# A change to a kernel

A Trainium2 kernel in raw Bass. Each change is traced through the code before it is run; then its result is given, and at the end why.

## The inputs

From the reference program:

~~~python
D_MODEL = 1024
BATCH = 1
SEQ = 512
DEPTH = 1
DEC_BATCH = 1
DEC_SEQ = 32
PAST_LEN = 128
CHUNK = 64
N_HEADS = D_MODEL // 128
HEAD_DIM = 64
V_DIM = 2 * HEAD_DIM
QK_WIDTH = N_HEADS * 2 * HEAD_DIM
V_WIDTH = N_HEADS * V_DIM
ROT_DIM = HEAD_DIM // 4
ROPE_THETA = 500000.0
ATTN_SCALE = HEAD_DIM ** -0.5
Q_BLOCK = 128
POOL_WINDOWS = (2, 4, 8, 16)
N_POOL_GROUPS = 4
POOL_WIDTH = D_MODEL // 2
POOL_GROUP_DIM = POOL_WIDTH // N_POOL_GROUPS
POOL_BUF = max(POOL_WINDOWS) - 1
N_EXPERT_GROUPS = 4
EXPERTS_PER_GROUP = 4
N_EXPERTS = N_EXPERT_GROUPS * EXPERTS_PER_GROUP
EXPERT_TOP_K = 2
EXPERT_HIDDEN = D_MODEL // 2
IN_WIDTH = POOL_WIDTH + 2 * QK_WIDTH + V_WIDTH + 2 * D_MODEL
IN_SPLITS = (POOL_WIDTH, POOL_WIDTH + QK_WIDTH, POOL_WIDTH + 2 * QK_WIDTH, POOL_WIDTH + 2 * QK_WIDTH + V_WIDTH)
RMS_EPS = 1e-6
kernel_name = 'hybrid_pool_diffattn_hiermoe_stream_step'
~~~

The reference program's inputs, by name, type and shape:

~~~text
x_prompt: float32 [1, 512, 1024]
x_sample: float32 [1, 32, 1024]
cache_k: float32 [1, 1, 128, 8, 128]
cache_v: float32 [1, 1, 128, 8, 128]
state_pool: float32 [1, 1, 15, 512]
norm_mix_g: float32 [1, 1024]
w_in: float32 [1, 1024, 5632]
b_gate: float32 [1, 2048]
lambda_q1: float32 [1, 64]
lambda_k1: float32 [1, 64]
lambda_q2: float32 [1, 64]
lambda_k2: float32 [1, 64]
subln_g: float32 [1, 128]
pool_w: float32 [1, 4, 128, 128]
pool_scale: float32 [1, 512]
w_pool_branch: float32 [1, 512, 1024]
w_attn_branch: float32 [1, 1024, 1024]
w_out: float32 [1, 1024, 1024]
norm_ffn_g: float32 [1, 1024]
w_router_group: float32 [1, 1024, 4]
b_router_group: float32 [1, 4]
w_router_expert: float32 [1, 4, 1024, 4]
b_router_expert: float32 [1, 4, 4]
w_expert_gate: float32 [1, 16, 1024, 512]
w_expert_up: float32 [1, 16, 1024, 512]
w_expert_down: float32 [1, 16, 512, 1024]
final_norm_g: float32 [1024]
~~~

## The kernel

This version passes the check below. Parts that the changes do not touch are left out, as marked.

~~~python
import math
from contextlib import ExitStack
import concourse.bass as bass
import numpy as np
from concourse import mybir
F32 = mybir.dt.float32
F32R = mybir.dt.float32r
I32 = mybir.dt.int32
ALU = mybir.AluOpType
ACT = mybir.ActivationFunctionType
AX = mybir.AxisListType
P = 128
D = 1024
# ... lines 14 to 17 left out
NT = 5
LAST = P - DEC
HEADS, HD, CHUNK = 8, 64, 64
ORDER = (0, 1, 2, 4, 3)
# ... lines 22 to 27 left out
EXPERTS, EG, EPG, HID = 16, 4, 4, 512
Q0, GATE0 = POOLW, POOLW + 3 * D
NEG = -1e30
CLAMP, SQ_SCALE, MAP_SCALE = 2.0 ** 100, 2.0 ** -40, 2.0 ** -9
TILES_PER_EXPERT = -(-TOK // P)
ROWS = TILES_PER_EXPERT * EXPERTS
TILE_COLS = TILES_PER_EXPERT + 1
TAIL = 2
# ... lines 36 to 40 left out
RA, S, RM = 4, 4, 24
C_ID, C_COS, C_SIN, C_INV, C_TRI, C_ONE = 0, 128, 288, 448, 508, 636
C_IOTA, C_VAL, C_LIST, C_STEP, C_TILE, C_NONE, C_SLOT, C_W = (
    764, 780, 785, 795, 799, 805, 806, 934)
def constants():
    c = np.zeros((P, C_W), np.float32)
    c[:, C_ID:C_ID + P] = np.eye(P)
    pos = np.arange(NT * P).reshape(NT, P)
    pos[4] = np.concatenate([np.arange(SEQ - LAST, SEQ), PAST + np.arange(DEC)])
# ... lines 50 to 72 left out
def build(nc, a, o):
    base0 = nc.sbuf_base
    base0 = (base0 + 63) // 64 * 64
    K = 1024
    ends = [0]
    def at(name, off, shape, dt=F32):
        n = int(np.prod(shape[1:])) * 4
        ends[0] = max(ends[0], off + n)
        return nc.alloc_sbuf_tensor_at(name, shape, dt, offset=base0 + off)
    def region(off):
        pos = [off]
        def take(name, shape, dt=F32):
# ... lines 85 to 87 left out
        take.pos = pos
        return take
    with ExitStack() as ctx:
        sem = lambda n: ctx.enter_context(nc.semaphore(n))
# ... lines 92 to 95 left out
        cst = small("cst", [P, C_W])
# ... lines 97 to 105 left out
        rsx = small("rsx", [P, NT])
# ... lines 107 to 117 left out
        rb = small("rb", [P, EG + EXPERTS])
# ... lines 119 to 123 left out
        keep = small("keep", [P, NT])
# ... lines 125 to 128 left out
        HR = 58 * K + 64
# ... lines 130 to 169 left out
        slot_hot = at("slot_hot", r3.pos[0], [P, 2, NT, P], F32R)
# ... lines 171 to 176 left out
        oht = r3("oht", [P, 2, NT, EXPERTS])
# ... lines 178 to 187 left out
        gate = at("gate", 170 * K, [P, KD, TOK])
        rawA = at("rawA", 187 * K, [P, RA, SLOT])
        rawM = at("rawM", 99 * K, [P, RM, SLOT])
        r5 = region(195 * K)
        h2T = r5("h2T", [P, KD, P])
        lg = r5("lg", [P, NT, EG + EXPERTS])
        ra = [r5(f"ra{i}", [P, NT, EXPERTS]) for i in range(4)]
        chosen = r5("chosen", [P, 2, NT, EXPERTS])
        pk = r5("pk", [P, 2, NT])
        pj = r5("pj", [P, 2, NT])
        ge = r5("ge", [P, 2, NT, TILE_COLS])
# ... lines 199 to 209 stand in the diff
        sq15 = at("sq15", 167 * K, [P, D])
        gb = at("gb", 203 * K, [P, D])
        rot = at("rot", 203 * K, [P, 4, 160])
        fin = at("fin", 203 * K + 160, [P, NT, HEADS])
        clamped = at("clamped", 96 * K + 256, [P, NT, P])
        ckv = at("ckv", 203 * K + 3584, [P, 2, P])
        stt = at("stt", 116 * K, [16, POOLW])
        pst = at("pst", 203 * K, [P, 2, POOLW])
        assert ends[0] + base0 <= nc.sbuf_usable_end, (ends[0], base0, nc.sbuf_usable_end)
        ps = ctx.enter_context(nc.psum_tensor("ps", [P, 8, 512], F32))
        h2d = nc.dram_tensor("h2_rows", [TOK, D], F32, kind="Internal").ap()
        acc_rows = nc.dram_tensor("sum_rows", [TOK, D], F32, kind="Internal").ap()
        id_in, cst_in, w_small, rows_in = sem("id_in"), sem("cst_in"), sem("w_small"), [sem(f"rows_in{t}") for t in range(NT)]
        raw_in = [sem(f"raw_in{i}") for i in range(RA)]
        raw_h = [sem(f"raw_head{i}") for i in range(RA)]
        hi_done, lo_done, mm_done = sem("hi_done"), sem("lo_done"), sem("mm_done")
        dch, ach = sem("dve_chain"), sem("act_chain")
        ms_done, rt_done, xn_done, xt_mm, xt_hi, xt_lo = (sem(n) for n in (
            "ms_done", "root_done", "xn_done", "xt_mm", "xt_hi", "xt_lo"))
        st_in, st_mm, st_ev, pad_done = sem("state_in"), sem("state_mm"), sem("state_ev"), sem("pad_done")
        last_mm, ws_act, ws_dve, pool_done, dh_done, dl_done = (sem(n) for n in (
            "last_mm", "ws_act", "ws_dve", "pool_done", "pool_hi", "pool_lo"))
        out_done, lam_s, lam_e, lam_done = sem("out_done"), sem("lam_sums"), sem("lam_exp"), sem("lam_done")
        acc_mm, acc_ev, rope_done, vhi_done, vlo_done, ckv_in, kv_out = (sem(n) for n in (
            "acc_mm", "acc_ev", "rope_done", "vhi_done", "vlo_done", "ckv_in", "kv_out"))
        tr_mm, tr_hi, tr_lo, sc_mm, nb_done, exp_done, am_done, ta_mm, ath_done, atl_done, av_mm, av_ev = (
            sem(n) for n in ("tr_mm", "tr_hi", "tr_lo", "sc_mm", "nb_done", "exp_done", "am_done", "ta_mm",
                             "ath_done", "atl_done", "av_mm", "av_ev"))
        sq_done, cl_done, an_done, at_mm, at_hi, at_lo = sem("sq_done"), sem("clamp_done"), sem("an_done"), sem("at_mm"), sem("at_hi"), sem("at_lo")
        ab_sum, ab_hi, ab_lo, o_mm, o_ev = (sem(n) for n in (
            "ab_sum", "ab_hi", "ab_lo", "o_mm", "o_ev"))
        gb_in, h2_done, h2_mm, h2_ev, lg_mm, gd_done, ge_done, sel_done, pos_mm, hot_done, ls_mm, id_done, xg_clear = (
            sem(n) for n in ("gain_in", "h2_done", "h2_mm", "h2_ev", "lg_mm", "gd_done", "ge_done",
                             "sel_done", "pos_mm", "hot_done", "list_mm", "id_done", "xg_clear"))
        eps_done, warm_chain, dec_done = sem("eps_done"), sem("warm_chain"), sem("dec_done")
        cum_done, gb_mm, gb_ev, gate_done = sem("cum_done"), sem("gate_mm"), sem("gate_ev"), sem("gate_done")
        sp_go, pl_mm, pa_half, part_mm = sem("sp_go"), sem("pool_map"), sem("pool_branch_half"), sem("gate_part")
        m_raw = [sem(f"m_raw{i}") for i in range(RM)]
        m_hi, m_lo, m_mm, p_go, xg_mm, xg_hi, xg_lo = (sem(n) for n in (
            "m_hi", "m_lo", "m_mm", "pool_go", "xg_mm", "xg_hi", "xg_lo"))
        si_done, hid_done, hid_mm, hid_hi, hid_lo, y_ev = (sem(n) for n in (
            "silu_done", "hid_done", "hid_mm", "hid_hi", "hid_lo", "y_ev"))
        g_in = [sem(f"gather_in{i}") for i in range(2)]
        y_out = [sem(f"y_out{i}") for i in range(2)]
        Y0 = (3 * 16, 2 * 16)
        EXTRA = (ROWS - EXPERTS) // 2
        LAST_SQUARES = 3 * NT + 4
# ... lines 257 to 262 stand in the diff
        acc_in, wgt_done, lw_mm, lw_done = sem("acc_in"), sem("wgt_done"), sem("lw_mm"), sem("lw_done")
        y15_sum, rs15, y15_done = sem("last_sum"), sem("last_scale"), sem("last_done")
        g_ch, s_ch = sem("gather_copy"), sem("scatter_copy")
        id_m = cst[:, C_ID:C_ID + P]
        col = lambda t: slice(P * t, P * t + P) if t < 4 else slice(TOK - P, TOK)
        w_in = a["w_in"][0]
        def columns(w, c0, rows0, rows=4):
# ... lines 270 to 298 left out
        def keys_at(t):
            return slice(PLACE[t], PLACE[t] + (P * (t + 1) if t < 4 else 2 * P))
        FINAL = (4, 0, 1, 2, 3)
        AT_BANKS = (4, 6, 4, 6, 4)
        TOKEN_PARTS = (slice(0, 2 * P), slice(2 * P, TOK))
        LAST_TILE = ORDER[-1]
        HALVES = (slice(0, HD), slice(HD, P))
# ... lines 306 to 312 stand in the diff
                return 512 if n == jobs[MAP][2][0] else SLOT
            return WH if n < GB0 else SLOT
        def later_source(n):
            if n < AB0:
                m, q = divmod(n - GB0, 2)
                return columns(w_in, GATE0 + D + 256 * m, 4 * q)
            if n < O0:
# ... lines 320 to 344 left out
        def _(sp):
            xp, xs = a["x_prompt"][0], a["x_sample"][0]
            sp.dma_start(x[:, 0, :], xp[0:P]).then_inc(rows_in[0], 16)
            def load(n, src):
                if n >= RA:
                    sp.wait_ge(lo_done, n - RA + 1)
                sp.dma_start(raw_view(n, src), src).then_inc(raw_in[n % RA], 16)
# ... lines 352 to 359 left out
            sp.dma_start(cst[:, P:C_W], a["cst"][:, P:C_W]).then_inc(cst_in, 16)
# ... lines 361 to 366 left out
            sp.dma_start(wr[:, :, 0:EG], a["w_router_group"][0].rearrange("(k p) g -> p k g", p=P)).then_inc(w_small, 16)
# ... lines 368 to 371 left out
            sp.dma_start(rb[:, 0:EG], a["b_router_group"][0].partition_broadcast(P)).then_inc(w_small, 16)
            sp.dma_start(rb[:, EG:20], a["b_router_expert"][0].rearrange("g e -> (g e)").partition_broadcast(P)).then_inc(w_small, 16)
# ... lines 374 to 420 left out
            for n in range(GB0 + 4, O0):
                src = later_source(n)
                load(n, src)
            sp.wait_ge(an_done, 1)
            sp.dma_start(gb[:], a["norm_ffn_g"][0].partition_broadcast(P)).then_inc(gb_in, 16)
# ... lines 426 to 440 left out
            early = [4] + list(range(9, RM - 2))
# ... lines 442 to 458 left out
            sp.wait_ge(h2_done, NT)
            for par in range(2):
                sp.wait_ge(y_out[par], Y0[par])
# ... lines 462 to 464 left out
            sp.dma_start(gb[:], a["final_norm_g"].partition_broadcast(P)).then_inc(gb_in, 16)
# ... lines 466 to 474 left out
            more = sp.value_load(over[0:1, 0:1], min_val=0, max_val=1)
            with sp.If(more > 0):
                with sp.Fori(0, (ROWS - EXPERTS) // 2) as eh:
                    first = sp.snap((2 * eh) % EXPERTS)
# ... lines 479 to 483 left out
            sp.wait_ge(y_out[0], 16 * pairs + Y0[0])
# ... lines 485 to 494 left out
            sp.wait_ge(y_out[1], 16 * pairs + Y0[1] + 16)
        @block.gpsimd
        def _(pool):
# ... lines 498 to 506 left out
            def scatter(i, ip, par, c=None):
# ... lines 508 to 513 left out
                pool.wait_ge(y_out[1 - par], 16 * ip + Y0[1 - par] + 16 * par)
                pool.sem_inc(p_go, 1)
                pool.indirect_dma_start(acc_rows[:, :], bass.IndirectOffsetOnAxis(ap=ydn[:, par:par + 1], axis=0),
                                        yb[:, par, :], None, bounds_check=TOK - 1, oob_is_err=False,
                                        compute_op=ALU.add).then_inc(y_out[par], 16)
            pool.wait_ge(norm_row, 16)
            pool.partition_broadcast(gb[:], gb[0:1, :]).then_inc(gb_in, 16)
            for i, t in enumerate(ORDER):
# ... lines 522 to 527 stand in the diff
                else:
                    pool.dma_start(h2d[SEQ:TOK], hb[LAST:P, i % 2, :]).then_inc(y_out[i % 2], 16)
            pool.wait_ge(xg_clear, 1)
            for par in range(2):
                pool.wait_ge(y_out[par], Y0[par])
            pool.wait_ge(id_done, 1)
            for par in range(2):
# ... lines 535 to 537 left out
            more = pool.value_load(over[0:1, 0:1], min_val=0, max_val=1)
# ... lines 539 to 557 left out
            pool.wait_ge(y_out[0], 16 * ip + Y0[0] + 16)
# ... lines 559 to 571 left out
            pool.indirect_dma_start(o["y_prompt"][0], bass.IndirectOffsetOnAxis(ap=idi[:, ROWS - 1:ROWS], axis=0),
                                    yb[:, 0, :], None, bounds_check=SEQ - 1, oob_is_err=False).then_inc(y_out[1], 16)
            pool.indirect_dma_start(o["y_sample"][0], bass.IndirectOffsetOnAxis(ap=ids[:], axis=0),
                                    yb[:, 0, :], None, bounds_check=DEC - 1, oob_is_err=False).then_inc(y_out[1], 16)
# ... lines 576 to 578 left out
        def _(act):
            def hi(n, w=None):
# ... lines 581 to 595 left out
                nc.scalar.activation(split_slot(n)[0][:, 0:w], rawA[:, n % RA, 0:w], ACT.Copy).then_inc(hi_done, 1)
# ... lines 597 to 601 left out
            def root(rows, t, scratch, done, src=x):
                roots[0] += 1
                nc.scalar.activation(scratch, src[rows, t, :], ACT.Square, accum_out=rsx[rows, t:t + 1]).then_inc(ach, 1)
                act.wait_ge(ach, roots[0])
# ... lines 606 to 613 left out
            act.dma_start(gb[0:1, :], a["norm_mix_g"]).then_inc(norm_row, 16)
            act.dma_start(cst[:, C_ID:C_ID + P], a["cst"][:, C_ID:C_ID + P]).then_inc(id_in, 16)
# ... lines 616 to 620 left out
            def rows_hi(t):
# ... lines 622 to 626 left out
                nc.scalar.activation(hTh[:, :, c0:c0 + n0].rearrange("p (b k) n -> p b k n", b=2), v,
                                     ACT.Copy).then_inc(xt_hi, 1)
# ... lines 629 to 641 left out
            nc.scalar.activation(U[:, :, BUF + SEQ:US], ps[:, 6, :].rearrange("p (g n) -> p g n", g=4)[:, :, 0:BUF],
                                 ACT.Copy).then_inc(st_ev, 1)
# ... lines 644 to 646 left out
            for j, (stage, i, chunks) in enumerate(jobs):
# ... lines 648 to 659 left out
                if stage == "u":
                    early, late = (ps[:, b + 2 * h:b + 2 * h + 2, :] for h in range(2))
# ... lines 662 to 664 left out
                    nc.scalar.activation(U[:, 2 * i:2 * i + 2, US:UW], late[:, :, n1:n1 + DEC], ACT.Copy).then_inc(ws_act, 1)
                elif stage == "gA":
# ... lines 667 to 670 left out
                    if i == 0:
                        act.wait_ge(pool_done, 1)
                        nc.scalar.activation(ddh[:], dd[:], ACT.Copy).then_inc(dh_done, 1)
# ... lines 674 to 704 left out
            def output(g, i):
                for c, t in enumerate(GROUPS[i]):
# ... lines 707 to 709 left out
                    scale = rinv[:, i % 2, c, 0:1]
# ... lines 711 to 713 left out
            def probs_hi(g, i):
                act.wait_ge(ta_mm, NGR * g + i + 1)
                nc.scalar.activation(ath[:], ps[:, 7, :].rearrange("p (k n) -> p k n", k=4), ACT.Copy).then_inc(ath_done, 1)
# ... lines 717 to 728 left out
            def attend(g, nxt, early=None, last=False):
# ... lines 730 to 735 left out
                nc.scalar.activation(vh[:, NT, :], ckv[:, 1, :], ACT.Copy).then_inc(vhi_done, 1)
                act.wait_ge(tr_mm, 2 * g + 1)
                nc.scalar.activation(qh[:, 0:SEQ], ps[:, 5, :], ACT.Copy)
                nc.scalar.activation(kh[:], ps[:, 6, :], ACT.Copy).then_inc(tr_hi, 1)
                act.wait_ge(tr_mm, 2 * g + 2)
                nc.scalar.activation(qh[:, SEQ:TOK], ps[:, 7, LAST:P], ACT.Copy)
                nc.scalar.activation(kth[:], ps[:, 7, P:3 * P], ACT.Copy).then_inc(tr_hi, 1)
                nxt(3)
                nxt(4)
                first = isinstance(g, int) and g == 0
# ... lines 746 to 770 left out
            def gate_block(b):
# ... lines 772 to 775 left out
                nc.scalar.activation(gate[:, b, :].rearrange("p (h n) -> p h n", h=2),
                                     ps[:, 2 * (b % 2):2 * (b % 2) + 2, 0:HALF], ACT.Copy).then_inc(gb_ev, 1)
# ... lines 778 to 781 left out
            def head(h, w_next=WH):
                n = H0 + 4 * h
                first = isinstance(h, int) and h == 1
# ... lines 785 to 790 left out
                attend(h - 1, lambda k: hi_head(k % 4, n + k, h + k // 4, WH if k == 3 else w_next),
                       early=lambda: evacuate(h, (0,)))
# ... lines 793 to 816 left out
            nc.scalar.activation(rsa[:], rsa[:], ACT.Sqrt, scale=1.0 / P).then_inc(rt_done, 1)
            split_to(AB0 + 1)
            def gate_part(b, h):
# ... lines 820 to 824 left out
                nc.scalar.activation(gate[:, b, tc], ps[:, 2 * (b % 2) + h, 0:tc.stop - tc.start], ACT.Copy).then_inc(gb_ev, 1)
            for b in (6, 7):
                gate_part(b, 0)
            for t in range(NT):
# ... lines 829 to 834 left out
                nc.scalar.activation(hTh[:, :, c0:c0 + n0].rearrange("p (b k) n -> p b k n", b=2), v,
                                     ACT.Copy, scale=sbg[:, 0:1]).then_inc(at_hi, 1)
# ... lines 837 to 841 left out
            for m in range(4):
                split_to(AB0 + 2 * m + (4 if m < 3 else 5))
                for b in ((slice(2 * m, 2 * m + 2),) if m < 3 else (slice(6, 7), slice(7, 8))):
                    act.wait_ge(ab_sum, m + 1 if m < 3 else b.stop - 3)
                    nc.scalar.activation(mh[:, b, :], mA[:, b, :], ACT.Copy).then_inc(ab_hi, 1)
            nc.scalar.activation(decm_hi, mA[:, :, SEQ:TOK], ACT.Copy).then_inc(ab_hi, 1)
            split_to(NCH - 1)
            def m_hi_split(n, par, c, rnd, first=False):
                slot = 12 * par + c
                act.wait_ge(m_raw[slot], 16 * (rnd + 1))
                if first:
                    act.wait_ge(o_mm, NT if c < 2 else 2 * NT)
# ... lines 854 to 859 stand in the diff
                act.wait_ge(o_ev, s + 1)
                roots[0] += 1
                nc.scalar.activation(rsq[:, 512 * (s % 2):512 * (s % 2) + 512], x[:, t, hs], ACT.Square, scale=D ** -0.5,
                                     accum_out=ssx[:, t, m:m + 1]).then_inc(ach, 1)
                act.wait_ge(h2_mm, s + 1)
                if s >= 2:
                    act.wait_ge(lg_mm, s - 1)
                elif s == 0:
                    act.wait_ge(lo_done, NCH)
                nc.scalar.activation(h2T[:, 4 * (s % 2):4 * (s % 2) + 4, :],
                                     ps[:, 4 + s % 2, :].rearrange("p (k n) -> p k n", k=4), ACT.Copy).then_inc(h2_ev, 1)
                if m:
                    act.wait_ge(ach, roots[0])
                    act.wait_ge(eps_added, 1)
# ... lines 874 to 880 stand in the diff
            def first_rows_hi():
                for b in range(2):
                    act.wait_ge(xg_mm, b + 1)
                    nc.scalar.activation(xh[:, 4 * b:4 * b + 4, :], ps[:, 2 + b, :].rearrange("p (k n) -> p k n", k=4),
                                         ACT.Copy).then_inc(xg_hi, 1)
            def rows_hi(i, par):
                act.wait_ge(xg_mm, i + 2)
                nc.scalar.activation(xh[:].rearrange("p (b k) n -> p b k n", b=2),
                                     ps[:, 2:4, :].rearrange("p b (k n) -> p b k n", k=4), ACT.Copy).then_inc(xg_hi, 1)
            def item(ip, par, row=None, final=False):
                i = 2 * ip + par
                n0 = 24 * ip + 12 * par
                row = bass.ds(i, 1) if row is None else slice(row, row + 1)
                def ahead(c):
# ... lines 895 to 905 left out
                for half in range(2):
# ... lines 907 to 911 left out
                    nc.scalar.activation(hh[:, 2 * half:2 * half + 2, :],
                                         ps[:, 4, 256 * half:256 * half + 256].rearrange("p (k n) -> p k n", k=2),
                                         ACT.Copy).then_inc(hid_hi, 1)
# ... lines 915 to 921 left out
                act.wait_ge(y_out[par], Y0[par] + 16 * ip)
                act.wait_ge(lw_done, 1)
                for b in range(2):
                    nc.scalar.activation(yb[:, par, 512 * b:512 * b + 512], ps[:, 5 + b, :], ACT.Copy,
                                         scale=lw[:, row]).then_inc(y_ev, 1)
            act.sem_inc(y_ev, 1)
            act.wait_ge(id_done, 1)
            more = act.value_load(over[0:1, 0:1], min_val=0, max_val=1)
# ... lines 930 to 933 left out
            def finish(ip):
# ... lines 935 to 937 left out
                def final_square(j):
# ... lines 939 to 942 left out
                    nc.scalar.activation(fsq[r, j % 2, :], fy[r, t, :], ACT.Square, accum_out=rsx[r, t:t + 1]).then_inc(ach, 1)
                    squared[j] = roots[0]
                def final_root(j):
                    t = FINAL[j]
                    r = every if t < 4 else slice(LAST, P)
                    act.wait_ge(ach, squared[j])
                    nc.scalar.activation(rsx[r, t:t + 1], rsx[r, t:t + 1], ACT.Sqrt, scale=1.0 / D, bias=eps[r]).then_inc(f_rt, 1)
# ... lines 950 to 957 left out
                for b in range(2):
# ... lines 959 to 961 left out
                    nc.scalar.activation(sq15[:, hs], yb[:, 1, hs], ACT.Square, accum_out=sum15[:, b:b + 1]).then_inc(ach, 1)
                last = roots[0]
                act.wait_ge(f_rt, 2)
                final_square(3)
                act.wait_ge(ach, last)
                act.wait_ge(rs15, 1)
                nc.scalar.activation(root15[:], sum15[:, 1:2], ACT.Sqrt, scale=1.0 / D, bias=sum15[:, 0:1]).then_inc(f_rt, 1)
# ... lines 969 to 981 left out
        def _(dve):
            V = nc.vector
            links = [0]
            def link(ins, base=0):
                links[0] += 1
                ins.then_inc(dch, 1)
                dve.wait_ge(dch, base + links[0])
# ... lines 989 to 1150 left out
            def join_sample(g):
                dve.wait_ge(acc_ev, NT * (g + 1))
                V.tensor_tensor(qkv[LAST:P, 4, :], ps[2 * DEC:LAST, 4, 0:384], qkv[LAST:P, 4, :],
                                ALU.add).then_inc(dec_done, 1)
            def rope(g, lk):
# ... lines 1156 to 1166 left out
                V.tensor_tensor(x2, tmp[2], tmp[3], ALU.add).then_inc(rope_done, 1)
# ... lines 1168 to 1192 left out
            def head(h, w_next=WH):
                n = H0 + 4 * h
                first = isinstance(h, int) and h == 1
# ... lines 1196 to 1231 left out
            V.tensor_scalar(rsa[:], rsa[:], P * EPS * SQ_SCALE, None, ALU.add).then_inc(ms_done, 1)
# ... lines 1233 to 1235 left out
            def scaled(t):
# ... lines 1237 to 1255 left out
            for m in range(4):
                b = 4 * (m % 2)
                acc = ps[:, b:b + 4, 0:HALF].rearrange("p (c h) n -> p c h n", c=2)
                four = lambda r: r.rearrange("p c (h n) -> p c h n", h=2)
# ... lines 1260 to 1271 left out
                V.tensor_tensor(mA[:, 2 * m:2 * m + 2, :], mA[:, 2 * m:2 * m + 2, :], gt[:], ALU.add).then_inc(ab_sum, 1)
# ... lines 1273 to 1275 left out
            for c in range(2):
                r = lambda v: v.rearrange("p (h n) -> p h n", h=2)
                link(V.tensor_tensor(r(gt[:, c, :]), ps[:, 4 + 2 * c:6 + 2 * c, 0:HALF], r(gate[:, 6 + c, :]), ALU.mult))
                V.tensor_tensor(mA[:, 6 + c, :], mA[:, 6 + c, :], gt[:, c, :], ALU.add).then_inc(ab_sum, 1)
# ... lines 1280 to 1286 left out
            def add_half(s):
                m, i = divmod(s, NT)
                t, hs = ORDER[i], slice(512 * m, 512 * m + 512)
                dve.wait_ge(o_mm, s + 1)
                if t < 4:
                    V.tensor_tensor(x[:, t, hs], ps[:, s % 4, :], x[:, t, hs], ALU.add).then_inc(o_ev, 1)
                else:
                    link(V.tensor_tensor(x[LAST:P, t, hs], ps[2 * DEC:LAST, s % 4, :], x[LAST:P, t, hs], ALU.add))
                    V.tensor_tensor(x[LAST:P, t, hs], ps[LAST:P, s % 4, :], x[LAST:P, t, hs], ALU.add).then_inc(o_ev, 1)
# ... lines 1296 to 1306 stand in the diff
                                       op0=ALU.mult, op1=ALU.mult).then_inc(h2_done, 1)
            def m_lo_split(c):
# ... lines 1309 to 1315 stand in the diff
                if s == 0:
                    split_to(NCH - 1)
            iota = cst[:, C_IOTA:C_IOTA + EXPERTS].unsqueeze(1).broadcast_to([P, NT, EXPERTS])
            link(V.tensor_tensor(order[:], iota, bc(cst[:, C_VAL:C_VAL + NT], EXPERTS), ALU.mult))
# ... lines 1320 to 1381 stand in the diff
            V.tensor_tensor(rt[:, 8:12, :].rearrange("p g t -> p t g"), gl, bc(gmax, EG), ALU.subtract)
# ... lines 1383 to 1388 stand in the diff
                                      oht[:, k].unsqueeze(2).broadcast_to([P, NT, TILE_COLS - 1, EXPERTS]), ALU.mult)
            ins.then_inc(hot_done, 1)
            dve.wait_ge(ge_done, 1)
            link(V.tensor_reduce(rt[:, 3, :], rt[:, 8:12, :].rearrange("p g t -> p t g"), AX.X, ALU.add))
            link(V.tensor_scalar(rt[:, 4, :], rt[:, 12, :], 1.0, None, ALU.add))
            link(V.tensor_tensor(rt[:, 4, :], rt[:, 4, :], rt[:, 3, :], ALU.mult))
            link(V.reciprocal(rt[:, 4, :], rt[:, 4, :]))
            link(V.tensor_copy(wgt[:, :, 0], rt[:, 4, :]))
# ... lines 1397 to 1403 stand in the diff
                                                 in0=item_hot[:, k].bitcast(F32).rearrange("p t j e -> p t (j e)"),
                                                 in1=w[:, :, k].unsqueeze(2).broadcast_to([P, NT, TILE_COLS * EXPERTS]),
                                                 op0=ALU.is_lt, op1=ALU.mult)
            ins.then_inc(wgt_done, 1)
# ... lines 1408 to 1416 stand in the diff
                dve.wait_ge(id_done, 2)
                link(V.tensor_scalar(ids[:], idi[:, ROWS - 1:ROWS], -float(SEQ), 2.0, ALU.add, ALU.mult))
                V.tensor_scalar(ids[:], ids[:], 1, None, ALU.logical_shift_right).then_inc(ids_done, 1)
            def item(ip, par, final=False):
                i = 2 * ip + par
                n0 = 24 * ip + 12 * par
                def ahead(c):
# ... lines 1424 to 1451 left out
                if final:
                    ahead(11)
# ... lines 1454 to 1456 left out
                ahead(11)
                ahead(12)
                rows(i + 1)
                for c in (13, 14):
                    ahead(c)
            def rows(i):
                dve.wait_ge(xg_hi, i + 2)
# ... lines 1464 to 1470 stand in the diff
                ks = slice(4 * b, 4 * b + 4)
# ... lines 1472 to 1477 stand in the diff
            more = dve.value_load(over[0:1, 0:1], min_val=0, max_val=1)
            with dve.Fori(0, EXPERTS // 2 - 1) as ip:
                for par in range(2):
                    item(ip, par)
            def finish(ip):
                item(ip, 0)
                item(ip, 1, final=True)
                turned = {}
                def turn_root(j, v):
                    dve.wait_ge(f_rt, j)
                    links[0] += 1
                    V.reciprocal(v, v).then_inc(dch, 1)
# ... lines 1490 to 1503 left out
                for b in range(2):
                    hs = slice(512 * b, 512 * b + 512)
                    dve.wait_ge(m_mm, 24 * ip + 24 + b)
                    V.scalar_tensor_tensor(out=yb[:, 1, hs], in0=ps[:, 5 + b, :], scalar=lw[:, ROWS - 1:ROWS], in1=xg[:, 0, hs],
                                           op0=ALU.mult, op1=ALU.add).then_inc(y15_sum, 1)
# ... lines 1509 to 1511 left out
                dve.wait_ge(ach, LAST_SQUARES)
                V.tensor_scalar(sum15[:, 0:1], sum15[:, 0:1], 1.0 / D, EPS, ALU.mult, ALU.add).then_inc(rs15, 1)
# ... lines 1514 to 1533 left out
        def _(pe):
            T = nc.tensor
# ... lines 1536 to 1732 left out
            def values(g, i):
# ... lines 1734 to 1783 left out
            last = HEADS - 1
# ... lines 1785 to 1850 left out
            def turn_half(s):
                m, i = divmod(s, NT)
                t = ORDER[i]
                pe.wait_ge(o_ev, s + 1)
                if s >= 2:
                    pe.wait_ge(h2_ev, s - 1)
                for k in range(4):
                    ins = T.transpose(ps[:, 4 + s % 2, P * k:P * k + P], x[:, t, 512 * m + P * k:512 * m + P * k + P], id_m)
                ins.then_inc(h2_mm, 1)
# ... lines 1860 to 1865 stand in the diff
                ins.then_inc(lg_mm, 1)
            def idle_products(n, bank, one, many):
                for _ in range(n):
                    T.matmul(ps[:, bank, :], one, many, start=True, stop=True)
            chunk = (wh[:, 0, 0:P], wl[:, 0, 0:512])
            slots = (slot_hot[:, 1, 0, :], slot_hot[:, 0, 0:4, :].rearrange("p t n -> p (t n)"))
            for s in range(2 * NT):
                m, i = divmod(s, NT)
                t, bank = ORDER[i], ps[:, s % 4, :]
# ... lines 1875 to 1878 left out
                for q in range(4):
# ... lines 1880 to 1885 left out
                    for j in (2 * q, 2 * q + 1):
                        if s == 0 and q == 3:
                            pe.wait_ge(ab_lo, j - 2)
                        wc = slice(512 * (j % 2), 512 * (j % 2) + 512)
                        if t < 4:
                            ins = three(bank, mh[:, j, col(t)], ml[:, j, col(t)], h[:, wc], l[:, wc], j == 0, j == KD - 1)
                        else:
                            both = decm[:, 2 * DEC * j:2 * DEC * j + P]
                            T.matmul(bank, both, h[:, wc], start=j == 0, stop=False)
                            ins = T.matmul(bank, both, l[:, wc], start=False, stop=j == KD - 1)
                    if q == 1 and s:
                        turn_half(s - 1)
                    if q == 2 and s == 2 * NT - 1:
                        logits_half(s - 1)
# ... lines 1900 to 1930 stand in the diff
                    ins = T.matmul(ps[:, 5, FIRST:ROWS], slot_hot[:, k, t, :],
                                   item_hot[:, k, t].rearrange("p j e -> p (j e)")[:, EXPERTS:TAIL + ROWS],
                                   start=(k == t == 0), stop=(k == 1 and t == NT - 1))
            ins.then_inc(ls_mm, 1)
            idle_products(IDLE[6], 2, *slots)
            def gathered(ip, par, i):
                pe.wait_ge(g_in[par], 16 * (ip + 1))
                if isinstance(i, int) and i == 0:
                    for b in range(2):
                        for k in range(4 * b, 4 * b + 4):
                            ins = T.transpose(ps[:, 2 + b, P * (k % 4):P * (k % 4 + 1)], xg[:, par, P * k:P * k + P], id_m)
# ... lines 1942 to 1996 left out
            more = pe.value_load(over[0:1, 0:1], min_val=0, max_val=1)
# ... lines 1998 to 2039 left out
    for name, shape in _OUTS:
# ... lines 2041 to 2044 left out
~~~

## The check

Each version is built for the chip and then run in the instruction-level simulator with its race detector on. The run must end, and the outputs must be finite and agree with the reference within bounds. A version can fail by a data race, a semaphore race, a deadlock, NaN or inf, wrong values, a read of memory that it has not written, or a refusal by the build. The simulator fills memory that was never written with NaN and refuses most reads of bytes that still belong to an earlier tile. The race detector takes semaphore waits and drains, with what follows from them, as order. Queue order serves between TensorE's matmuls and transposes, except in the row-tile case below; on another engine it does not order a compute instruction's write after an earlier compute instruction's read, whatever the distance. It also counts as data races, when nothing orders them, two engines on one PSUM bank and 32-partition quadrant, reads included; two matmuls from different row tiles of one tiling mode into one bank and quadrant; and two Pool instructions in which different Q7 cores both read or both write the same 16 partitions, the cores being counted from each operand's start partition. A wait on an engine's compute instruction covers its earlier compute instructions. Most reads of SBUF or PSUM bytes last written under another tensor's name are refused, padding included.

## Change 1, to the kernel above

~~~diff
--- before.py
+++ after.py
@@ -199,11 +199,12 @@
         lw = r5("lw", [P, ROWS])
         rt = r5("rt", [P, 16, NT])
         order = r5("order", [P, NT, EXPERTS])
+        picked = r5("picked", [P, NT, EXPERTS])
         assert r5.pos[0] <= 203 * K, r5.pos[0]
         woh = [at(f"woh{i}", o * K, [P, 2, SLOT], F32R) for i, o in enumerate((99, 119))]
         wol = [at(f"wol{i}", o * K, [P, 2, SLOT], F32R) for i, o in enumerate((107, 127))]
         hb = at("hb", 187 * K, [P, 2, D])
-        item_hot = at("item_hot", 195 * K, [P, 2, NT, TILE_COLS, EXPERTS], F32R)
+        item_hot = at("item_hot", HR + 34 * K, [P, 2, NT, TILE_COLS, EXPERTS], F32R)
         fy = at("fy", 99 * K, [P, NT, D])
         ob = at("ob", 139 * K, [P, NT, D])
         fsq = at("fsq", 159 * K, [P, 2, D])
@@ -257,6 +258,8 @@
         ROOTS = (1, 2, 3, 5, 6)
         eps_added = sem("eps_added")
         norm_row = sem("norm_row")
+        scale_done, scaled_done, lg_read = sem("scale_done"), sem("scaled_done"), sem("logits_read")
+        AHEAD = NT - 2
         SUMS_IN = [32] * 4 + [48]
         f_out, f_rt, f_done = (sem(n) for n in ("f_out", "f_root", "f_done"))
         ids_done, f_late = sem("ids_done"), sem("f_late")
@@ -306,7 +309,7 @@
         X_BANKS = (4, 6, 2, 6, 2)
         U_CUT = 2 * P
         U_HALVES = (slice(0, U_CUT), slice(U_CUT, TOK))
-        IDLE = (3, 2, 24, 8, 5, 0, 9)
+        IDLE = (0, 2, 12, 3, 5, 0, 9, 1)
         FIRST = EXPERTS - TAIL
         def words(n):
             if n < H0:
@@ -522,6 +525,9 @@
                 if i == NT - 1:
                     pool.wait_ge(o_mm, 2 * NT)
                     pool.memset(xg[:], 0.0).then_inc(xg_clear, 1)
+                if i >= AHEAD:
+                    pool.wait_ge(scaled_done, i - AHEAD + 1)
+                    pool.tensor_tensor(hb[:, i % 2, :], hb[:, i % 2, :], gb[:], ALU.mult).then_inc(h2_done, 1)
                 pool.wait_ge(h2_done, i + 1)
                 if t < 4:
                     pool.dma_start(h2d[t * P:(t + 1) * P], hb[:, i % 2, :]).then_inc(y_out[i % 2], 16)
@@ -854,6 +860,10 @@
                 else:
                     act.wait_ge(m_mm, n - S + 2)
                 nc.scalar.activation(wh[:, (c + 1) % S, :], rawM[:, slot, :], ACT.Copy).then_inc(m_hi, 1)
+            def scale_rows(i):
+                act.wait_ge(scale_done, i - AHEAD + 1)
+                act.wait_ge(y_out[i % 2], 16 * (i // 2))
+                nc.scalar.activation(hb[:, i % 2, :], x[:, ORDER[i], :], ACT.Copy, scale=rsx[:, i:i + 1]).then_inc(scaled_done, 1)
             for s in range(2 * NT):
                 m, i = divmod(s, NT)
                 t, hs = ORDER[i], slice(512 * m, 512 * m + 512)
@@ -874,7 +884,10 @@
                     nc.scalar.activation(rsx[:, i:i + 1], ssx[:, t, 1:2], ACT.Sqrt, bias=ssx[:, t, 0:1]).then_inc(rt_done, 1)
                 if s in (NT + 1, NT + 2):
                     m_hi_split(s - NT - 1, 0, s - NT - 1, 0, first=True)
+                if s == 2 * NT - 2:
+                    scale_rows(AHEAD)
             m_hi_split(2, 0, 2, 0, first=True)
+            scale_rows(NT - 1)
             act.wait_ge(gd_done, 1)
             nc.scalar.activation(rt[:, 8:13, :], rt[:, 8:13, :], ACT.Exp).then_inc(ge_done, 1)
             warm(ACT.Silu)
@@ -1296,11 +1309,15 @@
             def row_scale(i):
                 dve.wait_ge(o_ev, NT + i + 1)
                 dve.wait_ge(rt_done, NT + 2 + i)
-                link(V.reciprocal(rsx[:, i:i + 1], rsx[:, i:i + 1]))
-            def normal_rows(i, scaled=False):
+                ins = V.reciprocal(rsx[:, i:i + 1], rsx[:, i:i + 1])
+                if i >= AHEAD:
+                    ins.then_inc(scale_done, 1)
+                    dve.wait_ge(scale_done, i - AHEAD + 1)
+                else:
+                    link(ins)
+            def normal_rows(i):
                 t = ORDER[i]
-                if not scaled:
-                    row_scale(i)
+                row_scale(i)
                 if i >= 2:
                     dve.wait_ge(y_out[i % 2], 16 * (i // 2))
                 V.scalar_tensor_tensor(out=hb[:, i % 2, :], in0=x[:, t, :], scalar=rsx[:, i:i + 1], in1=gb[:],
@@ -1309,7 +1326,7 @@
                 dve.wait_ge(m_hi, c + 1)
                 sl = (c + 1) % S
                 V.tensor_tensor(wl[:, sl, :], rawM[:, c, :], wh[:, sl, :].bitcast(F32), ALU.subtract).then_inc(m_lo, 1)
-            bc = lambda r, n: r.unsqueeze(2).broadcast_to([P, NT, n])
+            bc = lambda r, n: r.unsqueeze(2).broadcast_to([P, r.shape[1], n])
             raw = lambda bank: ps[:, bank, 0:NT * 20].rearrange("p (t n) -> p t n", t=NT)
             for s in range(NT):
                 add_half(s)
@@ -1320,62 +1337,87 @@
             dve.wait_ge(ach, 2 * NT)
             V.tensor_scalar(ssx[:, :, 0], ssx[:, :, 0], EPS, None, ALU.add).then_inc(eps_added, 1)
             dve.wait_ge(gb_in, 32)
-            for i in range(NT):
-                if i == NT - 1:
-                    normal_rows(i - 1)
-                    dve.wait_ge(lg_mm, 2 * NT - 1)
-                    early = lg[:, 0:NT - 1, :]
-                    link(V.tensor_tensor(early, raw(7)[:, 0:NT - 1, :], early, ALU.add))
-                    link(V.tensor_tensor(early, early, bc(rsx[:], 20)[:, 0:NT - 1, :], ALU.mult))
-                    V.tensor_tensor(early, early, rb[:].unsqueeze(1).broadcast_to([P, NT - 1, 20]), ALU.add)
-                add_half(NT + i)
-                if i == 0:
-                    dve.wait_ge(lg_mm, NT)
-                    link(V.tensor_copy(lg[:], raw(6)))
-                if 1 <= i < NT - 1:
-                    normal_rows(i - 1)
-                if 2 <= i < 4:
-                    m_lo_split(i - 2)
+            gl, el = lg[:, :, 0:EG], lg[:, :, EG:20]
+            gmax, m1, m2 = rt[:, 0, :], rt[:, 1, :], rt[:, 2, :]
+            def finish_logits(ts):
+                part, n = lg[:, ts, :], ts.stop - ts.start
+                V.tensor_tensor(part, raw(7)[:, ts, :], part, ALU.add).then_inc(lg_read, 1)
+                dve.wait_ge(lg_read, 1 if ts.start == 0 else 2)
+                link(V.tensor_tensor(part, part, bc(rsx[:, ts], 20), ALU.mult))
+                link(V.tensor_tensor(part, part, rb[:].unsqueeze(1).broadcast_to([P, n, 20]), ALU.add))
+            def first_max(ts, src, n, m, out, scratch, op=ALU.is_equal):
+                link(V.tensor_reduce(m[:, ts], src, AX.X, ALU.max))
+                link(V.tensor_tensor(scratch, src, bc(m[:, ts], n), ALU.is_equal))
+                link(V.tensor_tensor(scratch, scratch, order[:, ts, 0:n], ALU.mult))
+                link(V.tensor_reduce(rt[:, 15, ts], scratch, AX.X, ALU.min))
+                link(V.tensor_tensor(out, iota[:, ts, 0:n], bc(rt[:, 15, ts], n), op))
+            def select(ts):
+                n = ts.stop - ts.start
+                others, inside, rest, scratch = (r[:, ts, :] for r in ra)
+                first_max(ts, gl[:, ts, :], EG, gmax, others[:, :, 0:EG], scratch[:, :, 0:EG], ALU.not_equal)
+                four = lambda r: r.rearrange("p t (g e) -> p t g e", g=EG)
+                link(V.tensor_scalar(others[:, :, 0:EG], others[:, :, 0:EG], NEG, None, ALU.mult))
+                link(V.tensor_tensor(four(inside), four(el[:, ts, :]),
+                                     others[:, :, 0:EG].unsqueeze(3).broadcast_to([P, n, EG, EPG]), ALU.add))
+                first_max(ts, inside, EXPERTS, m1, chosen[:, 0, ts, :], scratch)
+                link(V.scalar_tensor_tensor(out=rest, in0=chosen[:, 0, ts, :], scalar=2 * NEG, in1=inside, op0=ALU.mult, op1=ALU.add))
+                first_max(ts, rest, EXPERTS, m2, chosen[:, 1, ts, :], scratch)
+                V.tensor_tensor(picked[:, ts, :], chosen[:, 0, ts, :], chosen[:, 1, ts, :], ALU.add).then_inc(sel_done, 1)
+            kt = lambda r, n: r.unsqueeze(3).broadcast_to([P, 2, r.shape[2], n])
+            row = lambda c, n, m: cst[:, c:c + n].unsqueeze(1).unsqueeze(1).broadcast_to([P, 2, m, n])
+            values = cst[:, C_LIST:C_LIST + 2 * NT].rearrange("p (k t) -> p k t", k=2)
+            positions = (ps[:, 6, 192:192 + AHEAD * EXPERTS].rearrange("p (t e) -> p t e", t=AHEAD),
+                         ps[:, 7, 128:128 + (NT - AHEAD) * EXPERTS].rearrange("p (t e) -> p t e", t=NT - AHEAD))
+            def list_values(ts):
+                v = values[:, :, ts]
+                V.tensor_tensor(oht[:, :, ts, TAIL:], chosen[:, :, ts, :EXPERTS - TAIL], kt(v, EXPERTS - TAIL), ALU.mult)
+                link(V.tensor_tensor(oht[:, :, ts, :TAIL], chosen[:, :, ts, EXPERTS - TAIL:], kt(v, TAIL), ALU.mult))
+            def place(ts, part):
+                n = ts.stop - ts.start
+                dve.wait_ge(pos_mm, part + 1)
+                pos = positions[part].unsqueeze(1).broadcast_to([P, 2, n, EXPERTS])
+                c, k_, j_, g_ = chosen[:, :, ts, :], pk[:, :, ts], pj[:, :, ts], ge[:, :, ts, :]
+                link(V.tensor_tensor(c, c, pos, ALU.mult))
+                link(V.tensor_reduce(k_, c, AX.X, ALU.add))
+                link(V.tensor_tensor(g_[:, :, :, 0:4], kt(k_, 4), row(C_STEP, 4, n), ALU.is_ge))
+                link(V.tensor_reduce(j_, g_[:, :, :, 0:4], AX.X, ALU.add))
+                link(V.scalar_tensor_tensor(out=k_, in0=j_, scalar=float(-P), in1=k_, op0=ALU.mult, op1=ALU.add))
+                link(V.tensor_tensor(g_, kt(j_, TILE_COLS), row(C_TILE, TILE_COLS, n), ALU.is_equal))
+                V.tensor_tensor(item_hot[:, :, ts, 0, :], kt(g_[:, :, :, 0], EXPERTS), oht[:, :, ts, :], ALU.mult)
+                for k in range(2):
+                    ins = V.tensor_tensor(slot_hot[:, k, ts, :], pk[:, k, ts].unsqueeze(2).broadcast_to([P, n, P]),
+                                          cst[:, C_SLOT:C_SLOT + P].unsqueeze(1).broadcast_to([P, n, P]), ALU.is_equal)
+                    ins.then_inc(hot_done, 1)
+            ahead, late = slice(0, AHEAD), slice(AHEAD, NT)
+            add_half(NT)
+            dve.wait_ge(lg_mm, NT)
+            link(V.tensor_copy(lg[:], raw(6)))
+            add_half(NT + 1)
+            normal_rows(0)
+            add_half(NT + 2)
+            normal_rows(1)
+            m_lo_split(0)
+            normal_rows(2)
+            add_half(NT + 3)
+            dve.wait_ge(lg_mm, NT + AHEAD)
+            finish_logits(ahead)
+            select(ahead)
+            row_scale(AHEAD)
+            m_lo_split(1)
+            dve.wait_ge(lg_mm, 2 * NT - 1)
+            finish_logits(slice(AHEAD, NT - 1))
+            add_half(NT + 4)
+            list_values(ahead)
+            dve.wait_ge(ach, 3 * NT)
+            place(ahead, 0)
             row_scale(NT - 1)
             dve.wait_ge(lg_mm, 2 * NT)
             link(V.tensor_tensor(lg[:, NT - 1, :], raw(7)[:, NT - 1, :], lg[:, NT - 1, :], ALU.add))
             link(V.scalar_tensor_tensor(out=lg[:, NT - 1, :], in0=lg[:, NT - 1, :], scalar=rsx[:, NT - 1:NT], in1=rb[:],
                                         op0=ALU.mult, op1=ALU.add))
-            gl, el = lg[:, :, 0:EG], lg[:, :, EG:20]
-            def first_max(src, n, m, onehot, scratch):
-                link(V.tensor_reduce(m, src, AX.X, ALU.max))
-                link(V.tensor_tensor(scratch, src, bc(m, n), ALU.is_equal))
-                link(V.tensor_tensor(scratch, scratch, order[:, :, 0:n], ALU.mult))
-                link(V.tensor_reduce(rt[:, 15, :], scratch, AX.X, ALU.min))
-                link(V.tensor_tensor(onehot, iota[:, :, 0:n], bc(rt[:, 15, :], n), ALU.is_equal))
-            gmax, m1, m2 = rt[:, 0, :], rt[:, 1, :], rt[:, 2, :]
-            first_max(gl, EG, gmax, ra[0][:, :, 0:EG], ra[1][:, :, 0:EG])
-            link(V.tensor_scalar(ra[0][:, :, 0:EG], ra[0][:, :, 0:EG], -NEG, NEG, ALU.mult, ALU.add))
-            link(V.tensor_tensor(ra[1][:].rearrange("p t (g e) -> p t g e", g=EG), el.rearrange("p t (g e) -> p t g e", g=EG),
-                                 ra[0][:, :, 0:EG].unsqueeze(3).broadcast_to([P, NT, EG, EPG]), ALU.add))
-            first_max(ra[1][:], EXPERTS, m1, chosen[:, 0], ra[3][:])
-            link(V.scalar_tensor_tensor(out=ra[2][:], in0=chosen[:, 0], scalar=2 * NEG, in1=ra[1][:], op0=ALU.mult, op1=ALU.add))
-            first_max(ra[2][:], EXPERTS, m2, chosen[:, 1], ra[3][:])
-            V.tensor_tensor(ra[1][:], chosen[:, 0], chosen[:, 1], ALU.add).then_inc(sel_done, 1)
-            kt = lambda r, n: r.unsqueeze(3).broadcast_to([P, 2, NT, n])
-            row = lambda c, n: cst[:, c:c + n].unsqueeze(1).unsqueeze(1).broadcast_to([P, 2, NT, n])
-            values = cst[:, C_LIST:C_LIST + 2 * NT].rearrange("p (k t) -> p k t", k=2)
-            V.tensor_tensor(oht[:, :, :, TAIL:], chosen[:, :, :, :EXPERTS - TAIL], kt(values, EXPERTS - TAIL), ALU.mult)
-            link(V.tensor_tensor(oht[:, :, :, :TAIL], chosen[:, :, :, EXPERTS - TAIL:], kt(values, TAIL), ALU.mult))
-            normal_rows(NT - 1, scaled=True)
-            dve.wait_ge(pos_mm, 1)
-            pos = ps[:, 7, 0:NT * EXPERTS].rearrange("p (t e) -> p t e", t=NT).unsqueeze(1).broadcast_to([P, 2, NT, EXPERTS])
-            link(V.tensor_tensor(chosen[:], chosen[:], pos, ALU.mult))
-            link(V.tensor_reduce(pk[:], chosen[:], AX.X, ALU.add))
-            link(V.tensor_tensor(ge[:, :, :, 0:4], kt(pk[:], 4), row(C_STEP, 4), ALU.is_ge))
-            link(V.tensor_reduce(pj[:], ge[:, :, :, 0:4], AX.X, ALU.add))
-            link(V.scalar_tensor_tensor(out=pk[:], in0=pj[:], scalar=float(-P), in1=pk[:], op0=ALU.mult, op1=ALU.add))
-            link(V.tensor_tensor(ge[:], kt(pj[:], TILE_COLS), row(C_TILE, TILE_COLS), ALU.is_equal))
-            V.tensor_tensor(item_hot[:, :, :, 0, :], kt(ge[:, :, :, 0], EXPERTS), oht[:], ALU.mult)
-            for k in range(2):
-                ins = V.tensor_tensor(slot_hot[:, k], pk[:, k].unsqueeze(2).broadcast_to([P, NT, P]),
-                                      cst[:, C_SLOT:C_SLOT + P].unsqueeze(1).broadcast_to([P, NT, P]), ALU.is_equal)
-                ins.then_inc(hot_done, 1)
+            select(late)
+            list_values(late)
+            place(late, 1)
             dve.wait_ge(cum_done, 1)
             link(V.tensor_reduce(rt[:, 7, 0:1], ps[:, 6, 128:128 + EXPERTS], AX.X, ALU.max))
             V.tensor_scalar(over[:], rt[:, 7, 0:1], float(P), None, ALU.is_gt)
@@ -1383,6 +1425,10 @@
             V.tensor_tensor(rt[:, 12, :], m2, m1, ALU.subtract).then_inc(gd_done, 1)
             dve.wait_ge(ls_mm, 1)
             V.tensor_scalar(idi[:, 0:FIRST], ps[:, 5, 0:FIRST], float(NO_ROW), None, ALU.add).then_inc(id_done, 1)
+            for part, ts in enumerate((ahead, late)):
+                ins = V.scalar_tensor_tensor(out=keep[:, ts], in0=positions[part][:, :, EXPERTS - 1], scalar=float(P),
+                                             in1=picked[:, ts, EXPERTS - 1], op0=ALU.is_lt, op1=ALU.mult)
+            link(ins)
             for k in range(2):
                 ins = V.tensor_tensor(item_hot[:, k, :, 1:, :],
                                       ge[:, k, :, 1:].unsqueeze(3).broadcast_to([P, NT, TILE_COLS - 1, EXPERTS]),
@@ -1397,7 +1443,7 @@
             link(V.tensor_tensor(wgt[:, :, 1], rt[:, 4, :], rt[:, 12, :], ALU.mult))
             link(V.tensor_copy(wgh[:], wgt[:]))
             link(V.tensor_tensor(wgl[:], wgt[:], wgh[:].bitcast(F32), ALU.subtract))
-            dve.wait_ge(hot_done, 3)
+            dve.wait_ge(hot_done, 5)
             for part, w in ((0, wgh[:].bitcast(F32)), (1, wgl[:])):
                 for k in range(2):
                     ins = V.scalar_tensor_tensor(out=item_w[:, part, k], scalar=-0.5,
@@ -1408,9 +1454,6 @@
             dve.wait_ge(ls_mm, 2)
             V.tensor_scalar(idi[:, FIRST:ROWS], ps[:, 5, FIRST:ROWS], float(NO_ROW), None, ALU.add).then_inc(id_done, 1)
             def tail_lists():
-                place = ps[:, 7, 0:NT * EXPERTS].rearrange("p (t e) -> p t e", t=NT)[:, :, EXPERTS - 1]
-                link(V.scalar_tensor_tensor(out=keep[:], in0=place, scalar=float(P), in1=ra[1][:, :, EXPERTS - 1],
-                                            op0=ALU.is_lt, op1=ALU.mult))
                 link(V.scalar_tensor_tensor(out=keep[:], in0=keep[:], scalar=float(4 * NO_ROW),
                                             in1=cst[:, C_LIST:C_LIST + NT], op0=ALU.mult, op1=ALU.add))
                 V.tensor_scalar(kept[:], keep[:], float(NO_ROW), None, ALU.add)
@@ -1464,7 +1507,6 @@
                 V.tensor_tensor(xl[:].rearrange("p (b k) n -> p b k n", b=2),
                                 ps[:, 2:4, :].rearrange("p b (k n) -> p b k n", k=4),
                                 xh[:].bitcast(F32).rearrange("p (b k) n -> p b k n", b=2), ALU.subtract).then_inc(xg_lo, 2)
-            tail_lists()
             dve.sem_inc(hid_done, 1)
             for b in range(2):
                 dve.wait_ge(xg_hi, b + 1)
@@ -1472,6 +1514,7 @@
                 V.tensor_tensor(xl[:, ks, :], ps[:, 2 + b, :].rearrange("p (k n) -> p k n", k=4), xh[:, ks, :].bitcast(F32),
                                 ALU.subtract).then_inc(xg_lo, 1)
             m_lo_split(2)
+            tail_lists()
             dve.wait_ge(lw_mm, 1)
             link(V.tensor_copy(lw[:], ps[:, 4, ROWS:2 * ROWS]))
             V.tensor_tensor(lw[:], ps[:, 4, 2 * ROWS:3 * ROWS], lw[:], ALU.add).then_inc(lw_done, 1)
@@ -1860,6 +1903,8 @@
             def logits_half(s):
                 m, i = divmod(s, NT)
                 pe.wait_ge(h2_ev, s + 1)
+                if s >= 2 * NT - 2:
+                    pe.wait_ge(lg_read, s - 2 * NT + 3)
                 for k in range(4):
                     ins = T.matmul(ps[:, 6 + m, 20 * i:20 * i + 20], h2T[:, 4 * (s % 2) + k, :], wr[:, 4 * m + k, :],
                                    start=k == 0, stop=k == 3)
@@ -1900,31 +1945,43 @@
                 ins.then_inc(o_mm, 1)
                 if 0 < s < 2 * NT - 1:
                     logits_half(s - 1)
+            ones, tri = cst[:, C_ONE:C_ONE + P], cst[:, C_TRI:C_TRI + P]
+            flat = picked[:].rearrange("p t e -> p (t e)")
+            position = ps[:, 6, 192:192 + AHEAD * EXPERTS]
+            position_late = ps[:, 7, 128:128 + (NT - AHEAD) * EXPERTS]
+            es = lambda first, last: slice(first * EXPERTS, last * EXPERTS)
+            more = dict(skip_group_check=True)
+            pe.wait_ge(sel_done, 1)
+            T.matmul(position, tri, flat[:, es(0, AHEAD)], start=True, stop=False, **more)
+            for d in range(1, AHEAD):
+                ins = T.matmul(position[:, es(d, AHEAD)], ones, flat[:, es(0, AHEAD - d)], start=False, stop=d == AHEAD - 1, **more)
+            ins.then_inc(pos_mm, 1)
             idle_products(IDLE[0], 2, *chunk)
             turn_half(2 * NT - 1)
+            for first, last, to in ((1, 3, 0), (2, 3, 0), (0, 2, 0), (0, 1, 1)):
+                T.matmul(position_late[:, es(to, to + last - first)], ones, flat[:, es(first, last)], start=first == 1, stop=False, **more)
             idle_products(IDLE[1], 2, *chunk)
             logits_half(2 * NT - 1)
+            idle_products(IDLE[7], 2, *chunk)
+            def lists(ts, part):
+                for k in range(2):
+                    pe.wait_ge(hot_done, 2 * part + k + 1)
+                    for t in range(NT)[ts]:
+                        ins = T.matmul(ps[:, 5, 0:FIRST], slot_hot[:, k, t, :], item_hot[:, k, t, 0, TAIL:],
+                                       start=(part == k == t == 0), stop=(k == 1 and t == NT - 1))
+                return ins
+            lists(slice(0, AHEAD), 0)
             idle_products(IDLE[2], 2, *chunk)
-            pe.wait_ge(sel_done, 1)
-            ones, tri = cst[:, C_ONE:C_ONE + P], cst[:, C_TRI:C_TRI + P]
-            picked = ra[1][:].rearrange("p t e -> p (t e)")
-            T.matmul(ps[:, 7, 0:NT * EXPERTS], tri, picked, start=True, stop=False, skip_group_check=True)
-            for d in range(1, NT):
-                ins = T.matmul(ps[:, 7, d * EXPERTS:NT * EXPERTS], ones, picked[:, 0:(NT - d) * EXPERTS], start=False,
-                               stop=d == NT - 1, skip_group_check=True)
-            ins.then_inc(pos_mm, 1)
+            pe.wait_ge(sel_done, 2)
+            T.matmul(position_late, tri, flat[:, es(AHEAD, NT)], start=False, stop=False, **more)
+            T.matmul(position_late[:, es(1, 2)], ones, flat[:, es(AHEAD, NT - 1)], start=False, stop=True, **more).then_inc(pos_mm, 1)
             for t in range(NT):
-                ins = T.matmul(ps[:, 6, 128:128 + EXPERTS], ones, ra[1][:, t, :], start=t == 0, stop=t == NT - 1)
+                ins = T.matmul(ps[:, 6, 128:128 + EXPERTS], ones, flat[:, EXPERTS * t:EXPERTS * t + EXPERTS], start=t == 0, stop=t == NT - 1)
             ins.then_inc(cum_done, 1)
             idle_products(IDLE[3], 2, *chunk)
-            for k in range(2):
-                pe.wait_ge(hot_done, k + 1)
-                for t in range(NT):
-                    ins = T.matmul(ps[:, 5, 0:FIRST], slot_hot[:, k, t, :], item_hot[:, k, t, 0, TAIL:],
-                                   start=(k == t == 0), stop=(k == 1 and t == NT - 1))
-            ins.then_inc(ls_mm, 1)
+            lists(slice(AHEAD, NT), 1).then_inc(ls_mm, 1)
             idle_products(IDLE[4], 2, *slots)
-            pe.wait_ge(hot_done, 3)
+            pe.wait_ge(hot_done, 5)
             pe.wait_ge(id_done, 1)
             for k in range(2):
                 for t in range(NT):
~~~

### Trace

1. Hunks in order.
- Adds SBUF `picked` in `r5`; moves `item_hot` from 195K to `HR + 34 * K`.
- Adds semaphores `scale_done`, `scaled_done`, `lg_read`; `AHEAD` = 3.
- `IDLE` gains an eighth count.
- Pool multiplies `hb` by `gb` for i = 3, 4 and increments `h2_done`.
- ACT `scale_rows` writes `hb` from `x` and `rsx`, for i = 3 at s = 8 and for i = 4 after the loop.
- DVE `row_scale` signals `scale_done` for i ≥ 3; `bc` takes its middle size from the operand.
- DVE routing is split into tiles 0:3 and 3:5; positions lie in bank 6 at 192 and bank 7 at 128.
- `keep` is computed earlier; `hot_done` goes from 3 to 5; `tail_lists` moves.
- PE `logits_half` waits on `lg_read`; the position and list matmuls are split in two.

2. Space. `r5` in bytes per partition: `h2T` 4096, `lg` 400, `ra` 1280, `chosen` 640, `pk` 40, `pj` 40, `ge` 2·5·6·4 = 240, `lw` 80·4 = 320, `rt` 320, `order` 320, `picked` 320. The sum is 8016 of 8192. The rounding in `take` is left out. `item_hot` is 2·5·6·16·4 = 3840 bytes from 92K+64; the other tenants of that range are left out.

3. PE order near the end of the loop. At s = 8: `turn_half(7)`, `o_mm` = 9, `logits_half(7)`, `lg_mm` = 8. At s = 9: `turn_half(8)` at q = 1, `logits_half(8)` at q = 2, then `o_mm` = 10. After the loop: wait `sel_done` ≥ 1, position matmuls, `turn_half(9)`, four `position_late` matmuls, `logits_half(9)`.

4. DVE against that order. `add_half(8)` needs `o_mm` 9. `finish_logits(ahead)` needs `lg_mm` 8 and raises `lg_read` to 1. `logits_half(8)` waits for `8 - 10 + 3` = 1 and raises `lg_mm` to 9. DVE then passes `dve.wait_ge(lg_mm, 2 * NT - 1)` and calls `finish_logits(slice(3, 4))`, whose first instruction reads `raw(7)[:, 3:4, :]` from bank 7 and raises `lg_read` to 2. `logits_half(9)` waits for 2. The two logits writes to bank 7 are therefore kept apart from these reads.

5. Is the bank 7 read of step 4 also ordered against the `position_late` matmuls? They write `ps[:, 7, 128:160]` on all 128 partitions, before `logits_half(9)` and so before the wait on `lg_read` 2. `sel_done` ≥ 1 comes from `select(ahead)`, which precedes that read and covers nothing of it. `turn_half(9)` stands directly in front and waits `pe.wait_ge(o_ev, s + 1)` = 10. `o_ev` reaches 10 in `add_half(NT + 4)`, which DVE issues after `finish_logits(slice(AHEAD, NT - 1))` and its own `dve.wait_ge(lg_read, 2)`. That wait closes it. The next DVE read of bank 7 follows `lg_mm` 10, which covers the four matmuls.

6. Bank 6. DVE copies `raw(6)` after `lg_mm` 5, long before `sel_done` 1. PE writes `position` and raises `pos_mm` to 1; `place(ahead, 0)` reads it after that wait. The next PE write to bank 6 is the `cum_done` group at columns 128:144, after `sel_done` 2, which follows `place(ahead, 0)` on DVE. `place(late, 1)` reads only bank 7, so it can overlap the `cum_done` matmuls. The `keep` read of bank 6 follows `cum_done`. The Trainium skill, PSUM page, states that `first_mm` clears bits and not data, so columns 192:240 survive.

7. Accumulation in `position_late`. The four matmuls are (1,3,0) with start, writing columns 0:32 from tiles 1, 2; (2,3,0) adding tile 2 to 0:16; (0,2,0) adding tiles 0, 1 to 0:32; (0,1,1) adding tile 0 to 16:32. Slot 0 holds 1+2+0 and slot 1 holds 2+1+0, both correct. Then `logits_half(9)` runs `T.matmul(ps[:, 6 + m, 20 * i:20 * i + 20], ..., start=k == 0` with m = 1, i = 4: bank 7, columns 80:100, start set at k = 0. By the same page, that start clears the written-bits of the whole 2 KiB bank on the quadrants written. All four quadrants are written when the stationary `h2T[:, ..., :]` has 128 columns, as it has. Nothing sets the bits of columns 128:160 again: the idle products go to bank 2 and `lists` to bank 5.

8. Consequence. After `sel_done` 2, `T.matmul(position_late, tri, flat[:, es(AHEAD, NT)], start=False` finds the bits clear and overwrites columns 128:160. The counts of tiles 0 to 2 are lost; only the in-tile prefix remains, plus index 3 added into slot 1. Late tokens receive positions that collide with those of early tiles. `slot_hot` and `item_hot` then sum two list values into one slot of `ps[:, 5, 0:FIRST]`, and `idi` holds wrong row numbers. The simulator follows the written-bits, so this occurs on every schedule. The scatters printed carry `bounds_check` and `oob_is_err=False`, and `xg` is cleared to 0.0, so wrong indices above the bound do not fault there. The gather lines and the final row writes are left out; an output row never written would stay NaN.

9. `hb` path. `scale_rows(3)` waits `scale_done` 1 and `y_out[1]` ≥ 16, the store of i = 1. Pool waits `scaled_done` 1, multiplies and raises `h2_done` to 4; the count was 3 before, because Pool passed `h2_done` ≥ 3 at i = 2. `scale_rows(4)` waits `y_out[0]` ≥ 32, the stores of i = 0 and 2. Both Pool operands start at partition 0. `gb` is ordered through DVE's `gb_in` 32, and its reload waits `h2_done` 5. `row_scale(3)` needs `rt_done` 10, given at ACT s = 8, which needs `h2_mm` 9 from PE s = 9, q = 1, ahead of the `lg_read` wait, and DVE raised `lg_read` 1 earlier. No cycle forms. At i = 4 Pool waits `o_mm` 10, which depends on no Pool step.

10. `rsx` is read by `finish_logits(ahead)` at columns 0:3 after the linked reciprocals, and at column 3 after the `scale_done` self-wait. ACT and DVE both only read it in SBUF there.

11. Bank 5. `lists(ahead)` writes bank 5 after `hot_done` 1. ACT copies bank 5 at s = 9 into `h2T`; `logits_half(9)` waits `h2_ev` 10 before `lists`, which orders it. The group stays open from part 0 to part 1 with idle products in bank 2 only. `hot_done` counts 2, 4, 5, matching the waits `2 * part + k + 1` and 5. `dve.wait_ge(ach, 3 * NT)` guards early writes against ACT's squares; the address of `rsq` is left out.

12. `keep` reads bank 7 after `ls_mm` 1, while PE idles in bank 2 and later writes bank 5; the read now precedes `wgt_done`. The `select` rewrite with `not_equal` times `NEG` gives the same mask as before.

13. Weighing. The waits close the bank 7, bank 6, bank 5 and `hb` suspicions. The certain fault is steps 7 and 8: the start of `logits_half(9)` lands inside the open `position_late` group. The forecast is finite wrong values from misrouted tokens; NaN from unwritten output rows, or a check on groups, ranks lower, since `skip_group_check` is set on the position matmuls.

Verdict before the run: it gives wrong values (chance of passing: 7 in 100).

### Result

The version produced NaN or inf.

~~~text
output 0 (1, 512, 1024): relative error nan (under 2e-2 is asked for); farthest at (0, 134, 0): nan for 1.375082015991211; 20480 of 524288 elements are not finite
output 1 (1, 32, 1024): relative error 1.379e-01 (under 2e-2 is asked for); farthest at (0, 24, 858): -0.44657599925994873 for 0.33644166588783264
output 2 (1, 1, 512, 8, 128): relative error 2.336e-06 (under 2e-2 is asked for); farthest at (0, 0, 85, 6, 39): -3.9270169734954834 for -3.927043914794922
output 3 (1, 1, 512, 8, 128): relative error 2.333e-06 (under 2e-2 is asked for); farthest at (0, 0, 256, 7, 89): -4.575344085693359 for -4.575372695922852
output 4 (1, 1, 15, 512): relative error 2.319e-06 (under 2e-2 is asked for); farthest at (0, 0, 9, 233): -3.360339403152466 for -3.3603579998016357
output 5 (1, 1, 32, 8, 128): relative error 2.724e-06 (under 2e-2 is asked for); farthest at (0, 0, 17, 6, 102): -4.001084327697754 for -4.001105308532715
output 6 (1, 1, 32, 8, 128): relative error 2.717e-06 (under 2e-2 is asked for); farthest at (0, 0, 26, 4, 0): 3.5661263465881348 for 3.5661492347717285
output 7 (1, 1, 15, 512): relative error 3.535e-06 (under 2e-2 is asked for); farthest at (0, 0, 0, 459): 3.2917802333831787 for 3.2918009757995605
~~~

## Trying a fix

Steps 7 and 8 found it: the start in `logits_half(9)` clears bank 7's bits beneath `position_late`. The misrouting shows in output 1's 1.379e-01; output 0's 20480 non-finite elements are likely 20 unwritten rows of 1024. Outputs 2 to 7 agree.

~~~diff
--- before.py
+++ after.py
@@ -1908,5 +1908,5 @@
                 for k in range(4):
                     ins = T.matmul(ps[:, 6 + m, 20 * i:20 * i + 20], h2T[:, 4 * (s % 2) + k, :], wr[:, 4 * m + k, :],
-                                   start=k == 0, stop=k == 3)
+                                   start=k == 0 and s < 2 * NT - 1, stop=k == 3, skip_group_check=s == 2 * NT - 1)
                 ins.then_inc(lg_mm, 1)
             def idle_products(n, bank, one, many):
~~~

The start of the first `position_late` matmul clears all of bank 7. Without its own start, `logits_half(9)` at k = 0 therefore overwrites columns 80:100 and k = 1 to 3 add, while the bits of 128:160 stay set for the late tile sums. Order and waits are unchanged. The remaining risks are the group check, skipped as on the neighbouring position matmuls that share this bank's start, and a numerical slip hidden by the misrouting. A pass is likely. Chance of passing: 88 in 100.

The patched version passed the check.

The pass confirms that the start in `logits_half(9)` was the fault. The patch cures it and gives up no overlap, only the group check on those four matmuls; it was not run on a chip. That the non-finite elements are unwritten rows remains a likely reading, resting on left-out final writes. Issuing the four count matmuls after `pe.wait_ge(sel_done, 2)` would also serve, at the cost of counting early.

## Why change 1 failed

The rule comes from the Trainium skill, "PSUM — Partial Sum Buffer": a first matmul clears the written-bits of the whole bank on the quadrants it writes, and a later non-first matmul overwrites where bits are clear. The kernel before the change opened its bank 7 position group after the last logits, so no other start fell inside it.

By that page a chip would compute the same wrong positions without an error.

The trace in hindsight. Steps 7 and 8 found the fault, and their counts hold on recount. Step 9 says of the Pool wait for `o_mm` 10 that it "depends on no Pool step", which is false: `logits_half(8)` comes before `o_mm` 10 and waits for `lg_read` 1, which DVE raises after `normal_rows(2)` has waited for Pool's store of i = 0. That store stands earlier in Pool's order, so there is still no cycle. The symptom was ranked wrongly in step 13, which put "NaN from unwritten output rows" below finite wrong values.

That ranking rests on step 8: "The gather lines and the final row writes are left out". This is partly false. Two final writes are printed: `pool.indirect_dma_start(o["y_prompt"][0], ... ap=idi[:, ROWS - 1:ROWS]` and the `y_sample` one, both with `oob_is_err=False`. Step 8 did say that an output row never written would stay NaN, but it did not follow a bad index to a row that these two writes miss.

Step 12 checked the new place of the `keep` read for ordering and left its use in `tail_lists` aside. The line `scalar=float(4 * NO_ROW)` there shifts the row index of tokens flagged by `keep`, which suggests that those rows depend on the last scatter. A corrupted `idi` can then likely drop rows, and the check states that unwritten memory is NaN. That was reason to rank NaN at least as high as finite wrong values.

To carry over. When a change splits a PSUM accumulation group in time, list every `start` matmul into that bank, on the quadrants that the group uses, between its parts. When the corrupted values become scatter indices with `oob_is_err=False`, check whether output rows go unwritten before choosing between wrong values and NaN.
